# A change to a kernel

A Trainium2 kernel in Tile. Each change is traced through the code before it is run; then its result is given, and at the end why.

## The inputs

From the reference program:

~~~python
D_MODEL = 1024
BATCH = 1
SEQ = 1024
DEPTH = 2
DEC_BATCH = 8
DEC_SEQ = 4
PAST_LEN = 2048
PAGE_SIZE = 128
N_AB = (DEPTH + 1) // 2
N_ML = DEPTH // 2
A_HEADS = 8
HEAD_DIM = 64
A_WIDTH = A_HEADS * HEAD_DIM
A_BRANCHES = ((128, 1), (512, 4), (2048, 16))
A_WIN = 2048
A_STEPS = A_BRANCHES[0][0] // A_BRANCHES[0][1]
A_BLK = 128
ATTN_SCALE = HEAD_DIM ** -0.5
POOL_SIZES = (2, 4, 8, 16)
N_POOL = len(POOL_SIZES)
B_WIDTH = D_MODEL // 2
B_GROUP = B_WIDTH // N_POOL
POOL_BUF = max(POOL_SIZES) - 1
AB_IN = 3 * A_WIDTH + B_WIDTH
AB_MIX = A_WIDTH + B_WIDTH
ML_INNER = 2 * D_MODEL
ML_HEADS = 4
ML_HD = ML_INNER // ML_HEADS
ML_CONV = 4
ML_QKV_BLOCK = 4
ML_CHUNK = 64
D_FF = 4 * D_MODEL
RMS_EPS = 1e-6
LN_EPS = 1e-5
kernel_name = 'hybrid_dilated_pool_mlstm_step'
~~~

The reference program's inputs, by name, type and shape:

~~~text
x_prompt: float32 [1, 1024, 1024]
x_sample: float32 [8, 4, 1024]
cache_a_k: float32 [1, 8, 2048, 8, 64]
cache_a_v: float32 [1, 8, 2048, 8, 64]
state_pool: float32 [1, 8, 15, 512]
state_ml_C: float32 [1, 8, 4, 512, 512]
state_ml_n: float32 [1, 8, 4, 512]
state_ml_m: float32 [1, 8, 4]
state_ml_conv: float32 [1, 8, 3, 2048]
norm_mix: float32 [2, 1024]
norm_ffn: float32 [2, 1024]
norm_final: float32 [1024]
ab_w_in: float32 [1, 1024, 2048]
ab_w_pool: float32 [1, 4, 128, 128]
ab_pool_scale: float32 [1, 512]
ab_w_out: float32 [1, 1024, 1024]
ml_w_in: float32 [1, 1024, 4096]
ml_w_conv: float32 [1, 4, 2048]
ml_b_conv: float32 [1, 2048]
ml_w_q: float32 [1, 512, 4, 4]
ml_w_k: float32 [1, 512, 4, 4]
ml_w_v: float32 [1, 512, 4, 4]
ml_w_i: float32 [1, 6144, 4]
ml_b_i: float32 [1, 4]
ml_w_f: float32 [1, 6144, 4]
ml_b_f: float32 [1, 4]
ml_norm: float32 [1, 2048]
ml_skip: float32 [1, 2048]
ml_w_out: float32 [1, 2048, 1024]
ffn_w1: float32 [2, 1024, 4096]
ffn_w2: float32 [2, 4096, 1024]
~~~

## The kernel

This version passes the check below. Parts that the changes do not touch are left out, as marked.

~~~python
from contextlib import nullcontext
import numpy as np
import concourse.bass as bass
import concourse.tile as tile
from concourse import mybir
F32 = mybir.dt.float32
F32R = mybir.dt.float32r
AF = mybir.ActivationFunctionType
OP = mybir.AluOpType
PSUM = bass.MemoryType.PSUM
P = 128
D = 1024
KD = D // P
NPR = 1024
SB, ST = 8, 4
NSA = SB * ST
NT = NPR + NSA
CW = 384
# ... lines 19 to 23 left out
H, HD = 8, 64
NQT = NPR // P
# ... lines 26 to 31 left out
LC = 256
def chunks(total, width):
    return [(c, min(width, total - c)) for c in range(0, total, width)]
def weave(*steps, beat=lambda: None):
    order = sorted(((k + 0.5) / n, i) for i, (_, n) in enumerate(steps) for k in range(n))
    for _, i in order:
        next(steps[i][0], None)
        beat()
def late(n, gen):
    for _ in range(n):
        yield
    yield from gen
def steps(gen, n):
    for _ in range(n):
        next(gen, None)
def seqs(ap):
    return ap.rearrange("p (b t) -> p b t", b=SB)
class Net:
    def __init__(self, tc, a):
# ... lines 51 to 54 left out
        self.wpool = self.pool("wpool", bufs=2)
# ... lines 56 to 61 left out
        self.R = self.consts.tile([P, NT], F32, name="rstd")
# ... lines 63 to 67 left out
    def pool(self, name, bufs=1, side="left", **kw):
        cm = self.tc.tile_pool(name=name, bufs=bufs, side=side, **kw)
        p = cm.__enter__()
        self.cms.append((p, cm))
        return p
    def close(self, *pools):
        for q in pools:
            at = next(i for i, (p, _) in enumerate(self.cms) if p is q)
            self.cms.pop(at)[1].__exit__(None, None, None)
# ... lines 77 to 85 left out
    def pair(self, pool, shape, tag, bufs=1):
# ... lines 87 to 92 left out
    def wraw(self, src):
        raw = self.wpool.tile([P, 8, P], F32, name="wraw", tag="wraw", bufs=2)
        self.nc.sync.dma_start(raw, src)
        return raw
    def wparts(self, raw, n, eng, w=None):
        w = w or self.pair(self.wpool, [P, 8, P], "w", bufs=2)
        for k in chunks(8, 8 // n):
            k = slice(k[0], sum(k))
            self.split(w[0][:, k], w[1][:, k], raw[:, k], eng=eng)
        return w
    def mm3(self, ps, w, x, first=True, last=True, more=False):
        mm = self.nc.tensor.matmul
        mm(ps, w[0], x[0], start=first, stop=False, skip_group_check=more)
        mm(ps, w[0], x[1], start=False, stop=False, skip_group_check=more)
        mm(ps, w[1], x[0], start=False, stop=last, skip_group_check=more)
    def psum(self, bufs):
        self.pmm, self.tag, self.bufs = self.pool("pmm", space=PSUM), "mm", bufs
    def bank(self, width):
        return self.pmm.tile([P, 512], F32, name="mm", tag=self.tag, bufs=self.bufs)[:, :width]
    def product(self, w, x, c0, cw):
        ps = self.bank(cw)
        for _ in self.product_steps(ps, w, x, c0, cw, len(w)):
# ... lines 115 to 140 left out
    def tiles(pair, lo=0, hi=KD):
# ... lines 142 to 149 left out
    def square(self, src, m, c0, w, then=None):
# ... lines 151 to 155 left out
        else:
# ... lines 157 to 159 left out
            if m < KD - 2 or c0 + w < NT:
# ... lines 161 to 163 left out
        if m == KD - 1:
            steps = self.finish_norm(c0, w, self.parts.pop(c0))
            n = 1 if c0 + w == NT else 2
            self.after(n, lambda: (next(steps), self.after(n, lambda: then(c0, w, next(steps)) if then else next(steps))))
    def finish_norm(self, c0, n, parts, bank=None):
        nc = self.nc
        tiles = [min(t, n - P) for t, _ in chunks(n, P)]
        k = len(tiles)
        r = self.consts.tile([P, 4], F32, name="rcol", tag="rcol", bufs=2)[:, :k]
        bank = bank or (lambda: self.bank(512))
        pc = bank()
# ... lines 175 to 181 left out
        pr = bank()[:, :n]
        for i, t0 in enumerate(tiles):
            new = slice(i * P - t0, P)
# ... lines 185 to 191 left out
    def operands(self, hs, ops, k):
        tt = self.nc.vector.tensor_tensor
        def parts(i, rows):
            for c in range(2):
                self.split(ops[:, i, c, k, 0], ops[:, i, c, k, 1], hs[:, rows, c * CS:(c + 1) * CS])
                yield
        yield from parts(slice(0, 3), slice(1, 4))
# ... lines 199 to 203 left out
        yield from parts(slice(3, 7), slice(0, 4))
    def left_operands(self, raw, s):
# ... lines 206 to 208 left out
        def slot(srcs):
            self.wn ^= 1
            n = srcs.shape[1]
            w = self.wpool.tile([P, 2, 4, P], F32R, name="w", tag=f"w{self.wn}", bufs=2)
# ... lines 213 to 226 left out
    def down(self, x, de, ops, sums, take):
# ... lines 228 to 235 left out
        for mp in range(4):
            acc, out = {}, {}
            order = iter(self.ORDER)
            for n in range(4 * mp, 4 * mp + 4):
                prepare(n + 3)
                for w in ready.pop(0):
                    i = next(order)
                    for c in range(2):
                        if i == 0:
                            acc[c] = self.bank(CS)
# ... lines 246 to 255 left out
    def ffn(self, layer, x, xg, fed, plain=0, beside=None):
        nc, a = self.nc, self.a
        fp = self.pool("ffn", side="right")
        hs = [fp.tile([P, 4, HT], F32, name="hs0"), self.hs]
        rows = [[t[:, 2 * i:2 * i + 2].rearrange("p b t -> p (b t)") for i in range(2)] for t in hs]
        row0, row1 = (t.rearrange("p b t -> p (b t)") for t in hs)
        self.yo = [row0[:, i * 2 * CW:(i + 1) * 2 * CW].rearrange("p (k t) -> p k t", k=2) for i in range(2)]
        sums = [row1[:, i * 8 * P:(i + 1) * 8 * P].rearrange("p (s k c) -> p s k c", s=4, k=2) for i in range(2)]
# ... lines 264 to 276 left out
        def up(j, steps=iter(()), each=None):
            for i in range(2):
                w = self.wparts(take(), 1, nc.gpsimd)
                for c0, cw in CH:
                    ps = self.product(self.tiles(w), self.tiles(xg), c0, cw)
                    r = rows[j][i][:, c0:c0 + cw]
                    nc.vector.scalar_tensor_tensor(r, ps, 0.0, self.R[:, c0:c0 + cw], op0=OP.max, op1=OP.mult)
                    nc.scalar.activation(r, r, AF.Square)
                    next(steps, None)
# ... lines 286 to 289 left out
        def first():
            for i in range(2):
                for c0, cw in CH:
                    parts(i, rows[0][i][:, c0:c0 + cw], c0, cw)
# ... lines 294 to 298 left out
        if plain:
            pp = self.pool("plain", side="right")
            self.beside = beside = beside(pp)
            for f in range(plain):
                h = [self.pair(pp, [P, NT], "h", bufs=4) for _ in range(4)]
# ... lines 304 to 307 left out
            for _ in beside:
                pass
            self.close(pp)
        sp = self.pool("strassen", side="right")
# ... lines 312 to 315 left out
        h = [[flat[:, (2 * i + l) * NT:(2 * i + l + 1) * NT] for l in range(2)] for i in range(4)]
        wt = [[flat[:, 8 * NT + (2 * i + l) * 8 * P:][:, :8 * P].rearrange("p (k c) -> p k c", c=P) for l in range(2)] for i in range(2)]
        de = self.pool("de", space=PSUM)
# ... lines 319 to 323 left out
        up(1, first(), 2)
# ... lines 325 to 327 left out
        self.close(de, sp, fp)
    def project_into(self, x, unit, xs, fed=None, first=None, pool=None):
        cut = isinstance(xs, dict)
        for mps in ((0, 1, 2, 3),) if pool else ((0,), (1,), (2, 3)) if fed or cut else ((0,), (1,), (2,), (3,)):
            w = {mp: self.tiles(first.pop(0) if first else self.wunit(unit(mp), (pool[mp] if isinstance(pool, list) else pool) if mp < 2 else None))
# ... lines 333 to 341 left out
    def project(self, m, evac):
        w = self.tiles(self.wunit(self.a["ab_w_in"][m]))
        for c0, cw in CH:
            ps = self.bank(cw)
            yield from self.product_steps(ps, w, self.tiles(self.xg), c0, cw, 2)
            evac(c0, cw, ps)
    def outs(self, p):
        nc, a, ap = self.nc, self.a, self.ap
        own = self.own[p % 2]
        q, k = ([own.tile([P, NPR], F32R, name=f"{n}{hh}", tag=f"{n}{hh}") for hh in range(2)] for n in "qk")
        if p < 2:
            kl = own.tile([P, 2, NPR], F32R, name="kl", tag="w2" if p else "kl")
# ... lines 354 to 361 left out
        def halves(o, r, c0, cw):
            e = min(c0 + cw, NPR)
            for hh in range(2):
                own, other = (slice(i * HD, i * HD + HD) for i in (hh, 1 - hh))
                nc.scalar.activation(o[hh][own, c0:e], r[own, :e - c0], AF.Copy)
                yield r[own, :e - c0], o[hh][own, c0:e].bitcast(F32), o[hh][other, c0:e], own, e
        def q_out(c0, cw, ps):
            r = raw(cw)
            nc.vector.scalar_tensor_tensor(r, ps, HD ** -0.5, self.R[:, c0:c0 + cw], op0=OP.mult, op1=OP.mult)
            for src, hi, rest, _, _ in halves(q, r, c0, cw):
                nc.vector.tensor_tensor(rest, src, hi, op=OP.subtract)
            if c0 + cw == NT:
                s = r[:, cw - NSA:].rearrange("p (b t) -> p b t", t=ST)
                for hh in range(2):
                    rows = slice(hh * HD, hh * HD + HD)
                    o = self.qb[rows, p].rearrange("p b (t h) -> p b t h", h=H)
                    nc.gpsimd.tensor_copy(o[:, :, :, 2 * p + hh], s[rows])
        def k_out(c0, cw, ps):
# ... lines 380 to 382 left out
            for hh, (src, hi, rest, own, e) in enumerate(halves(k, r, c0, cw)):
                nc.gpsimd.tensor_copy(rest, hi)
                nc.vector.tensor_tensor(kl[hh][own, c0:e], src, hi, op=OP.subtract)
            if c0 + cw == NT:
                nc.gpsimd.tensor_copy(self.ks[:, p], r[:, cw - NSA:])
        def v_out(c0, cw, ps):
# ... lines 389 to 391 left out
            n = min(c0 + cw, NPR) - c0
# ... lines 393 to 398 left out
            g = slice(c0 // P, (c0 + n) // P)
# ... lines 400 to 404 left out
    def softmax(self, pool, pr, scores, mask):
        nc = self.nc
        st = pool.tile([P, 6], F32, name="st", tag="st", bufs=4)
        for i, (s, c0, c1) in enumerate(scores):
# ... lines 409 to 412 left out
        nc.scalar.activation(pr, pr, AF.Exp, bias=st[:, 3:4], accum_out=st[:, 4:5])
        nc.vector.reciprocal(st[:, 5:6], st[:, 4:5])
        nc.vector.tensor_scalar(pr, pr, st[:, 5:6], None, op0=OP.mult)
    def attend(self):
        nc, ap = self.nc, self.ap
        def scores(p, hh, i):
            q, k, kl, _ = self.qkv[p]
            n = (i + 1) * P
            ss = []
            for c0, cw in chunks(n, 512):
# ... lines 423 to 427 left out
            self.softmax(ap, pr, ss, self.mask[:, NPR - n:])
# ... lines 429 to 480 left out
        c0, cw = CH[c]
        sums = self.prs[c % 2][:, :2 * cw].rearrange("p (m t) -> p m t", m=2)
# ... lines 483 to 501 left out
    def begin(self):
        nc = self.nc
        def unit(m, w=None):
            raw = self.wpool.tile([P, 8, P], F32, name="wraw", tag="wraw", bufs=2)
# ... lines 506 to 515 left out
        for c, (c0, cw) in enumerate(CH):
            done = []
            for i, w in enumerate(ws):
                ps = self.bank(cw) if i < 2 else self.pat.tile([P, 512], F32, name="s", tag="s", bufs=3)[:, :cw]
                steps(self.product_steps(ps, w, self.tiles(self.xg), c0, cw, 8), 1)
# ... lines 521 to 526 left out
            for ps, (_, f) in zip(done, outs):
                f(c0, cw, ps)
    def attention(self):
        self.ap = self.pool("attn", side="right")
        self.pat = self.pool("pat", space=PSUM)
        self.own = [self.pool("pair", side="right"), self.ap]
        self.mask = self.ap.tile([P, NPR], F32, name="mask")
# ... lines 534 to 538 left out
        self.close(self.own[0])
        kp = self.pool("cache", side="right")
        self.uin = self.pool("uin")
        pmm = self.pmm
        scores = self.sample_scores(kp, lambda: [pmm.tile([P, 512], F32, name="mm", tag="mm", bufs=2)[:, :w] for w in (512, NSLOT - 512)])
        self.pmm, self.tag, self.bufs = self.pat, "s", 3
# ... lines 545 to 547 left out
        steps(scores, 1)
        self.close(kp, self.pat, self.ap, pmm)
# ... lines 550 to 567 left out
    def sample_values(self, sp):
# ... lines 569 to 571 left out
        for g in range(2):
# ... lines 573 to 584 left out
            for kt in range(8):
# ... lines 586 to 588 left out
                for b4 in range(4):
                    rows = slice(32 * b4, 32 * b4 + 32)
                    nc.tensor.matmul(po[rows], prt[:P if kt < 7 else NSA, kt, rows], vc[:, b4] if kt < 7 else self.vs,
# ... lines 592 to 599 left out
            for hh in range(2):
                rows = slice(hh * HD, (hh + 1) * HD)
                nc.vector.tensor_copy(ao[rows], pa[rows, :, hh])
            c0 = NPR + g * 16
            nc.sync.dma_start(self.att[:, :, c0:c0 + 16].rearrange("a p t -> p a t"), ao)
    def pool_input(self, g):
        nc, W = self.nc, PB + NPR
# ... lines 607 to 610 left out
        def enter(c0, cw, ps):
            e = min(c0 + cw, NPR) - c0
            nc.vector.tensor_tensor(U[:, PB + c0:PB + c0 + e], ps[:, :e], self.R[:, c0:c0 + e], op=OP.mult)
            if e < cw:
                nc.vector.tensor_tensor(us[:, :, PB:], seqs(ps[:, e:]), seqs(self.R[:, NPR:]), op=OP.mult)
# ... lines 616 to 621 left out
    def pool_mixer(self, up, b):
# ... lines 623 to 631 left out
        W = PB + NPR
        def group(g):
# ... lines 634 to 636 left out
            def out(c0, cw, ps):
                if enter:
                    enter(c0, cw, ps)
                e = min(c0 + cw, NPR) - c0
# ... lines 641 to 643 left out
                for _ in range(g + 1):
# ... lines 645 to 648 left out
                if c0 == 0:
                    i = lead
                    first = cur[:, lead:2 * lead]
                    nc.vector.tensor_tensor(first, first, corr[:, :lead], op=OP.mult)
                    nc.vector.tensor_tensor(first, first, U[:, PB:PB + lead], op=OP.subtract)
                ph = [t[:, :cw] for t in self.pair(up, [P, CW], "ph", bufs=3)]
# ... lines 655 to 660 left out
                self.split(ph[0][:, :e], ph[1][:, :e], cur[:, lead:lead + e])
                if e < cw:
                    self.split(seqs(ph[0][:, e:]), seqs(ph[1][:, e:]), cs)
                self.after(4, lambda f=mapped: f(c0, cw, ph))
            def mapped(c0, cw, ph, g=g):
                ps = self.bank(cw)
                self.mm3(ps, [t[:, g] for t in wp], ph)
# ... lines 668 to 671 left out
        for g, other in ((2, 3), (1, None), (0, None)):
            other = group(other) if other else iter(())
            for i, _ in enumerate(group(g)):
# ... lines 675 to 680 left out
    def open_stream(self):
        self.sp = self.pool("sums")
        self.hs = self.sp.tile([P, 4, HT], F32, name="hs")
        sums = self.hs.rearrange("p b t -> p (b t)")
        self.ss, self.sq = sums[:, :NT], [sums[:, NT + i * CW:NT + (i + 1) * CW] for i in range(2)]
        self.xp = self.pool("xp")
        self.x = self.xp.tile([P, KD, NT], F32, name="x")
# ... lines 688 to 690 left out
    def even_layer(self):
        nc, a, tc = self.nc, self.a, self.tc
        dram = self.dram = self.pool("dram", space=bass.MemoryType.DRAM)
        self.att = dram.tile([4, P, NT], F32, name="att")
        keep = self.pool("keep", side="right")
# ... lines 696 to 701 left out
        self.xgp = self.pool("xg0")
        self.xg = self.pair(self.xgp, [P, KD, NT], "xg")
        self.attention()
        self.psum(4)
        hl = self.pool("hl", side="right")
        b = [self.pair(hl, [P, NT], "hl", bufs=4) for _ in range(4)]
        self.pss = self.pool("pss", space=PSUM)
        sv = self.pool("values", side="right")
        up = self.pool("means")
        weave((self.pool_mixer(up, b), 40), (late(2, self.sample_values(sv)), 19))
        self.close(up, self.uin, sv, self.pss)
# ... lines 713 to 715 left out
        self.project_into(self.x, lambda mp: a["ab_w_out"][1, mp], b[::-1], first=w)
        ain = self.pool("ain", side="right")
        ar = [ain.tile([P, NT], F32, name="ar", tag="ar", bufs=4) for _ in range(4)]
        al = [self.pair(hl, [P, NT], "hl", bufs=4) for _ in range(4)]
        for p in range(4):
            nc.sync.dma_start(ar[p], self.att[p])
        for c0, cw in CH:
# ... lines 723 to 726 left out
        self.close(ain, hl, keep, self.pmm)
        self.psum(4)
    def gate_weights(self, gp, wif, gw, m):
# ... lines 730 to 732 left out
        ps = self.bank(16)
# ... lines 734 to 737 left out
    def up_project(self, keep):
        nc, a = self.nc, self.a
        ph = self.pool("phase1", side="right")
        self.psum(3)
        pgp = self.pool("pgate", space=PSUM)
        pgate = pgp.tile([P, 512], F32, name="pgate")
        gws = [ph.tile([P, 2, 32], F32, name=f"gw{i}") for i in range(2)]
        for t in gws:
            nc.gpsimd.memset(t, 0.0)
        pv = self.pool("pv", space=PSUM)
        hsel = ph.tile([36, 4, P], F32, name="hself")
        nc.sync.dma_start(hsel, a["hsel"])
        nc.gpsimd.tensor_copy(self.hsel, hsel)
        wif = ph.tile([P, 3, 16, 8], F32, name="wif")
        nc.sync.dma_start(wif, a["w_if"])
        conv0 = ph.tile([P, 16, SB, 3], F32, name="conv0")
        nc.sync.dma_start(conv0, a["state_conv"])
        pconv = ph.tile([P, 16, 3], F32, name="pconv")
        sconv = ph.tile([P, 16, SB, 3], F32, name="sconv")
        W = 3 + NPR
        n = W + SB * 7
        def project(m):
            w = self.tiles(self.wunit(a["ml_w_in"][m]))
            ext = ph.tile([P, n], F32, name="ext", tag="ext", bufs=2)
# ... lines 762 to 764 left out
            for c0, cw in CH:
                ps = self.bank(cw)
                yield from self.product_steps(ps, w, self.tiles(self.xg), c0, cw, 2)
                self.tick()
                e = min(c0 + cw, NPR)
                nc.vector.tensor_tensor(ext[:, 3 + c0:3 + e], ps[:, :e - c0], self.R[:, c0:e], op=OP.mult)
                if e < c0 + cw:
                    nc.vector.tensor_tensor(es[:, :, 3:], seqs(ps[:, e - c0:]), seqs(self.R[:, NPR:]), op=OP.mult)
            gw = gws[m % 2]
            self.gate_weights(ph, wif, gw, m)
            xh = self.pair(ph, [P, NT], "xm")
            xs = es[:, :, 3:]
            self.split(xh[0][:, :NPR], xh[1][:, :NPR], ext[:, 3:W], eng=nc.gpsimd)
            self.split(seqs(xh[0][:, NPR:]), seqs(xh[1][:, NPR:]), xs, eng=nc.gpsimd)
            nc.gpsimd.tensor_copy(pconv[:, m], ext[:, W - 3:W])
            nc.gpsimd.tensor_copy(sconv[:, m], es[:, :, 4:])
            ca = ph.tile([P, n], F32, name="ca", tag="ca", bufs=2)
            o = n - 3
            k = self.chan[:, m]
            nc.vector.tensor_scalar(ca[:, :o], ext[:, :o], k[:, 0:1], k[:, 4:5], op0=OP.mult, op1=OP.add)
            for j in (1, 2, 3):
                nc.vector.scalar_tensor_tensor(ca[:, :o], ext[:, j:j + o], k[:, j:j + 1], ca[:, :o], op0=OP.mult, op1=OP.add)
            sg = ph.tile([P, n], F32, name="sg", tag="sg")
            nc.scalar.activation(sg[:, :o], ca[:, :o], AF.Sigmoid)
            nc.vector.tensor_tensor(ca[:, :o], ca[:, :o], sg[:, :o], op=OP.mult)
            nc.sync.dma_start(self.cad[m], ca[:, :NPR])
            cs = seqs(ca[:, W:])[:, :, :ST]
            nc.gpsimd.tensor_copy(seqs(self.cas[:, m]), cs)
            self.made = m, gw, xh, ((1, ext[:, 3:W], xs), (0, ca[:, :NPR], cs))
        def follow(m, gw, xh, streams):
            wv = ph.tile([P, P], F32, name="wv", tag="wv", bufs=2)
            nc.sync.dma_start(wv, a["w_v"][m])
            wp = ph.tile([P, 2, P], F32R, name="wvp", tag="wvp", bufs=2)
            self.split(wp[:, 0], wp[:, 1], wv)
            vt = ph.tile([P, NQT, P], F32, name="vt", tag="vt", bufs=2)
            cols = slice(m * P, (m + 1) * P)
            def natural(out, t0, n, w):
                ps = pv.tile([P, 2, 2, P], F32, name="pv", tag="pv", bufs=2)[:w, :n]
                for j in range(n):
                    hi, lo = (t[:, t0 + j * P:t0 + j * P + w] for t in xh)
                    nc.tensor.matmul(ps[:, j].rearrange("p s c -> p (s c)"), hi, wp.rearrange("p s c -> p (s c)"), start=True, stop=False,
                                     skip_group_check=True)
                    nc.tensor.matmul(ps[:, j, 0], lo, wp[:, 0], start=False, stop=True, skip_group_check=True)
                half = ph.tile([P, 2, P], F32, name="half", tag="half", bufs=2)[:w, :n]
                nc.scalar.activation(half, ps[:, :, 1], AF.Copy)
                nc.vector.tensor_tensor(out, ps[:, :, 0], half, op=OP.add)
            for g in range(4):
                natural(vt[:, 2 * g:2 * g + 2], 2 * g * P, 2, P)
                yield
            nc.sync.dma_start(self.vd[:NPR, cols].rearrange("(j p) c -> p j c", p=P), vt)
            vs = ph.tile([NSA, 1, P], F32, name="vst", tag="vst", bufs=2)
            natural(vs, NPR, 1, NSA)
            nc.sync.dma_start(self.vd[NPR:, cols], vs[:, 0])
            yield
            for s, prompt, samples in streams:
                for i in range(4):
                    nc.tensor.matmul(pgate[32 * i:32 * i + 32, :LC], gw[:, s], prompt[:, i * LC:(i + 1) * LC], start=m == 0 and s == 1,
                                     stop=m == 15 and s == 0, skip_group_check=True)
                yield
            for i, (s, _, samples) in enumerate(streams):
                nc.tensor.matmul(pgate[32 * i:32 * i + 32, LC:LC + NSA], gw[:, s], samples, start=False, stop=m == 15,
                                 skip_group_check=True)
            yield
        def outer(m):
            w = self.tiles(self.wunit(a["ml_w_in"][16 + m]))
            so = self.sop.tile([P, NT], F32, name="so", tag="so")
            for c0, cw in CH:
                ps = self.product(w, self.tiles(self.xg), c0, cw)
                nc.vector.tensor_tensor(so[:, c0:c0 + cw], ps, self.R[:, c0:c0 + cw], op=OP.mult)
                if c0 + cw == NT:
                    nc.scalar.activation(so, so, AF.Sigmoid)
                    nc.sync.dma_start(self.sod[m], so[:, :NPR])
                    nc.gpsimd.tensor_copy(self.sos[:, m], so[:, NPR:])
                yield
        rest = (None for m in range(16) for _ in outer(m))
        left = 15
        for m in range(16):
            weave((project(m), 13), *([(late(3, follow(*self.made)), 11)] if m else []))
            if m:
                steps(rest, (48 - left) * m // 15 - (48 - left) * (m - 1) // 15)
            else:
                self.close(self.sp)
                self.sop = self.pool("sop")
        steps(rest, 3)
        steps(follow(*self.made), 8)
        nc.sync.dma_start(a["o_pconv"], pconv)
        nc.sync.dma_start(a["o_sconv"], sconv)
# ... lines 852 to 881 stand in the diff
        g8 = gp.tile([P, NT], F32, name="g8")
        nc.scalar.activation(g8[:, :LC], pgate[:, :LC], AF.Copy)
        nc.scalar.activation(g8[:64, LC:LC + NSA], pgate[:64, LC:LC + NSA], AF.Copy)
        ig, lf, mx = (gp.tile([4, NT], F32, name=n) for n in ("ig", "lf", "mx"))
        bs = g8[:4]
        comb = gp.tile([P, 36], F32, name="comb")
        nc.sync.dma_start(comb, a["comb"])
        bias = gp.tile([36, 1], F32, name="bif")
        nc.sync.dma_start(bias, a["b_if"])
        m0 = gp.tile([4, SB], F32, name="m0")
        nc.sync.dma_start(m0, a["state_m"])
        Q = gp.tile([P, NT], F32, name="Q")
        nc.gpsimd.memset(Q, 1.0)
# ... lines 895 to 915 stand in the diff
            if t:
                tt(bss[:, :, t], bss[:, :, t - 1], lfs[:, :, t], op=OP.add)
            tt(mxs[:, :, t], mxs[:, :, t - 1] if t else m0, lfs[:, :, t], op=OP.add)
            tt(mxs[:, :, t], mxs[:, :, t], igs[:, :, t], op=OP.max)
        nc.sync.dma_start(a["o_pm"], mx[:, NPR - 1:NPR])
# ... lines 921 to 930 stand in the diff
        nc.gpsimd.tensor_copy(prev[0][:, 1:], mx[:, :NPR].rearrange("p (c t) -> p c t", t=LC)[:, :-1, LC - 1])
        nc.gpsimd.tensor_copy(prev[1], m0)
        sc = gp.tile([4, 12], F32, name="sc")
        at = 0
        for (cols, n, L), pm in zip(groups, prev):
            uv, wv = (r[:, cols].rearrange("p (c t) -> p c t", t=L) for r in (u, w))
            q0, q1 = (Q[i:i + 4, cols].rearrange("p (c t) -> p c t", t=L) for i in (0, 32))
            tt(q0, uv, pm[:, :, None].to_broadcast([4, n, L]), op=OP.add)
            tt(q1, wv, uv[:, :, L - 1:].to_broadcast([4, n, L]), op=OP.add)
            tt(sc[:, at:at + n], uv[:, :, L - 1], pm, op=OP.add)
            at += n
        nc.vector.tensor_scalar(Q[64:68], mx, -1.0, None, op0=OP.mult)
        nc.vector.tensor_copy(Q[96:100], w)
        yield
        self.nat = keep.tile([P, 9, 4, 4], F32, name="nat")
        for g0 in (0, 4, 8):
            ps = self.bank(512)
            k = min(4, 9 - g0)
            rows = P if g0 < 8 else NSA
            for j in range(k):
                t0 = (g0 + j) * P
                nc.tensor.transpose(ps[:rows, j * P:(j + 1) * P], Q[:, t0:t0 + rows], self.ident)
            pq = ps[:rows, :k * P].rearrange("p (j q r) -> p j q r", q=4, r=32)
            for j in range(k):
                nc.scalar.activation(self.nat[:rows, g0 + j, :3], pq[:, j, :3, :4], AF.Exp)
            nc.scalar.activation(self.nat[:rows, g0:g0 + k, 3], pq[:, :, 3, :4], AF.Copy)
        ps = self.bank(48)
        for h in range(4):
            nc.tensor.matmul(ps[:, h * 12:(h + 1) * 12], self.hsel[:4, h].bitcast(F32), sc, start=True, stop=True)
        nc.scalar.activation(self.sc, ps.rearrange("p (h c) -> p h c", h=4), AF.Exp)
        self.scn = keep.tile([SB, 4], F32, name="scn")
        ps = self.bank(4)
        nc.tensor.transpose(ps[:SB], sc[:, 4:], self.ident[:4, :4])
        nc.scalar.activation(self.scn, ps[:SB], AF.Exp)
    def xbank(self):
        return self.px.tile([P, 512], F32, name="x", tag="x", bufs=3)
# ... lines 967 to 973 stand in the diff
        v = hp.tile([P, 4], F32, name="lv", tag="lv", bufs=2)[:rows]
        sts = []
        for s, (num, den, em) in enumerate(parts):
            st = hp.tile([P, 16], F32, name="ln", tag="ln", bufs=4)[:rows]
            sts.append(st)
            for i in range(2):
                nc.vector.bn_stats(st[:, 6 * i:6 * i + 6], num[:, i])
            nc.vector.scalar_tensor_tensor(st[:, 14:15], den, -1.0, den, op0=OP.mult, op1=OP.max)
            nc.vector.bn_aggr(st[:, 12:14], st[:, :12])
            nc.vector.tensor_tensor(st[:, 14:15], st[:, 14:15], em, op=OP.max)
            nc.vector.tensor_tensor(st[:, 15:16], st[:, 14:15], st[:, 14:15], op=OP.mult)
            nc.vector.scalar_tensor_tensor(v[:, s:s + 1], st[:, 15:16], 1e-5, st[:, 13:14], op0=OP.mult, op1=OP.add)
        nc.gpsimd.tensor_tensor(v[:, 2:2 + n], v[:, :n], self.mhalf[:rows, :n], op=OP.pow)
        yield
        for s, (st, (num, _, _)) in enumerate(zip(sts, parts)):
            nc.vector.scalar_tensor_tensor(st[:, 14:15], st[:, 12:13], -1.0, v[:, 2 + s:3 + s], op0=OP.mult, op1=OP.mult)
            nc.scalar.activation(hns[s].rearrange("p (s e) -> p s e", s=2), num, AF.Identity, scale=v[:, 2 + s:3 + s], bias=st[:, 14:15])
        yield
    def gated(self, h, hn, rows, sca, so, dst):
        nc = self.nc
        pt = self.xbank() if self.px else self.bank(512)
        for d in range(4):
            nc.tensor.transpose(pt[:, d * rows:(d + 1) * rows], hn[:, d * P:(d + 1) * P], self.ident[:rows, :rows])
        for d in range(4):
            nc.vector.scalar_tensor_tensor(sca[:, d], pt[:, d * rows:(d + 1) * rows], self.chan[:, 4 * h + d, 6:7], sca[:, d],
                                           op0=OP.mult, op1=OP.add)
        nc.gpsimd.tensor_tensor(sca, sca, so, op=OP.mult)
        nc.sync.dma_start(dst.rearrange("d p t -> p d t"), sca)
    def head_load(self, h, c):
        nc, hx = self.nc, self.hx
        heads = slice(4 * h, 4 * h + 4)
        ca = self.ho.tile([P, 4, LC], F32, name="ca", tag="ca", bufs=3)
        nc.sync.dma_start(ca, self.cad[heads, :, c * LC:(c + 1) * LC].rearrange("d p t -> p d t"))
        raws = []
        for i in range(2 if c == 0 else 0):
            raws.append(hx.tile([P, 4, P], F32, name="wqk", tag="wqk", bufs=2))
            nc.sync.dma_start(raws[-1], self.a["w_qk"][i, h])
        yield
        ch = self.pair(hx, [P, 4, LC], "ch")
        with self.tc.issue_after(self.mark.ins) if self.mark else nullcontext():
            for d, eng in ((slice(0, 2), nc.vector), (slice(2, 4), nc.gpsimd)):
                self.split(ch[0][:, d], ch[1][:, d], ca[:, d], eng=eng)
            if raws:
                self.wqk = [self.pair(hx, [P, 4, P], f"wp{i}") for i in range(2)]
            for w, raw in zip(self.wqk, raws):
                self.split(w[0], w[1], raw, eng=nc.gpsimd)
        self.loaded[4 * h + c] = ca, ch
        yield
    def head_chunk(self, h, c):
        nc, hx = self.nc, self.hx
        t0 = c * LC
        ca, ch = self.loaded.pop(4 * h + c)
        q, k = self.pair(hx, [P, 4, LC], "q", bufs=2), self.pair(hx, [P, 4, LC], "k")
        kf = hx.tile([P, 4, LC], F32, name="kf", tag="kf")
        for w in self.wqk:
            for d2 in (0, 2):
                ps = self.xbank().rearrange("p (d t) -> p d t", d=2)
                for d in range(2):
                    self.mm3(ps[:, d], [t[:, d2 + d] for t in w], [t[:, d2 + d] for t in ch])
                if w is self.wqk[0]:
                    self.split(q[0][:, d2:d2 + 2], q[1][:, d2:d2 + 2], ps)
                else:
                    f, hi, lo = (t[:, d2:d2 + 2] for t in (kf, *k))
                    nc.scalar.activation(f, ps, AF.Copy, scale=MHD ** -0.5)
                    nc.vector.tensor_copy(hi, f)
                    nc.vector.tensor_tensor(lo, f, hi.bitcast(F32), op=OP.subtract)
                yield
        def values():
            va = self.vaug[(4 * h + c) % 2]
            for r in range(2):
                vr = self.hc.tile([P, 512], F32, name="vr", tag="vr", bufs=2)
                nc.sync.dma_start(vr, self.vd[t0 + r * P:t0 + (r + 1) * P, h * MHD:(h + 1) * MHD])
                self.split(*(t[:, r, :, :256] for t in va), vr.rearrange("p (s e) -> p s e", s=2), eng=nc.gpsimd)
            return va
        va = self.hc and values()
        hb = self.hb
        ub = self.xbank()[:, :LC]
        nc.tensor.matmul(ub, self.hsel[:, h], self.urow[:, t0:t0 + LC], start=True, stop=True)
        e = hb.tile([P, 384], F32, name="e", tag="e")
        w0, w1 = (self.nat[:, 2 * c + r, 3, h:h + 1] for r in range(2))
        nc.vector.tensor_tensor(e[:, :P], ub[:, :P], self.causal, op=OP.add)
        nc.vector.tensor_tensor(e[:, LC:], ub[:, P:], self.causal, op=OP.add)
        nc.scalar.activation(e[:, P:LC], ub[:, P:], AF.Exp, bias=w0)
        nc.scalar.activation(e[:, :P], e[:, :P], AF.Exp, bias=w0)
        nc.scalar.activation(e[:, LC:], e[:, LC:], AF.Exp, bias=w1)
        yield
        ps = self.xbank()
        for r, o, s0 in ((0, ps[:, :LC], 0), (1, ps[:, LC:384], P)):
# ... lines 1062 to 1064 left out
        A = self.pair(hb, [P, 384], "A", bufs=2)
        self.split(A[0], A[1], e, eng=nc.gpsimd)
        yield
        kn = self.pair(hb, [P, 2, MHD], "kn")
        for r in range(2):
            ps = self.xbank().rearrange("p (d c) -> p d c", d=4)
# ... lines 1071 to 1082 left out
    def head_out(self, h, c):
        nc, hp = self.nc, self.hc
# ... lines 1085 to 1123 left out
        for s in range(2):
            num = self.ho.tile([P, 2, 258], F32, name="num", tag="num", bufs=2)
            for half in range(2):
                ps = self.nbank()[:, :258]
                for r in range(s + 1):
                    b0 = LC if r else s * P
# ... lines 1130 to 1137 left out
    def head_end(self, h, c):
        nums, sca = self.nums.pop(4 * h + c)
        so = self.ho.tile([P, 4, LC], F32, name="so", tag="so")
        self.nc.sync.dma_start(so, self.sod[4 * h:4 * h + 4, :, c * LC:(c + 1) * LC].rearrange("d p t -> p d t"))
        hns = [self.ho.tile([P, 512], F32, name="hn", tag="hn", bufs=2) for _ in range(2)]
        yield from self.normalise([(num[:, :, :256], num[:, 0, 256:257], self.nat[:, 2 * c + s, 2, h:h + 1]) for s, num in enumerate(nums)],
                                  P, hns)
        for s, hn in enumerate(hns):
            cols = slice(c * LC + s * P, c * LC + (s + 1) * P)
            self.gated(h, hn, P, sca[:, :, s * P:(s + 1) * P], so[:, :, s * P:(s + 1) * P], self.yd[4 * h:4 * h + 4, :, cols])
            yield
    def sample_heads(self):
        nc, a, hp = self.nc, self.a, self.hc
        qk = [self.hb.tile([P, 16, NSA], F32, name=f"sqk{i}") for i in range(2)]
        for h in range(4):
            ps = [self.sbank()[:, :P] for _ in range(2)]
            for i in range(2):
                raw = self.hx.tile([P, 4, P], F32, name="wqk", tag="wqk", bufs=2)
# ... lines 1156 to 1174 left out
                ahead.append(hp.tile([P, 4, MHD], F32, name="c0", tag="c0", bufs=3))
# ... lines 1176 to 1179 left out
        for h in range(4):
            heads = slice(4 * h, 4 * h + 4)
# ... lines 1182 to 1187 left out
            nc.sync.dma_start(vs, self.vd[NPR:, h * MHD:(h + 1) * MHD])
# ... lines 1189 to 1192 left out
            ps = self.sbank()
# ... lines 1194 to 1197 left out
            ps = self.sbank()
# ... lines 1199 to 1211 left out
            ub = self.sbank()
            nc.tensor.matmul(ub[:NSA, :NSA], self.hsel[:, h, :NSA], self.urow[:, NPR:], start=True, stop=True)
            e = hp.tile([NSA, NSA], F32, name="se", tag="se")
            nc.vector.tensor_tensor(e, ub[:NSA, :NSA], smask, op=OP.add)
            nc.scalar.activation(e, e, AF.Exp, bias=nat[:, 3])
            yield
            ps = self.sbank()
# ... lines 1219 to 1225 left out
            ps = self.sbank()
# ... lines 1227 to 1230 left out
            acc = self.px.tile([P, 512], F32, name="acc", tag="acc", bufs=1)
# ... lines 1232 to 1242 left out
            ps = self.sbank()
            nc.tensor.matmul(ps[:NSA], self.fold, four, start=True, stop=True)
            nc.scalar.activation(num, ps[:NSA], AF.Copy, scale=nat[:, 0])
            yield
            ps = self.sbank()
            nc.tensor.matmul(ps[:NSA], e3, v3, start=True, stop=True)
            nc.vector.tensor_tensor(num, ps[:NSA], num, op=OP.add)
            yield
            ps = self.sbank()
            nc.tensor.matmul(ps[:NSA, :1], e, self.ones[:NSA, :1], start=True, stop=True)
            nc.vector.scalar_tensor_tensor(st[:, 1:2], st[:, 0:1], nat[:, 0], ps[:NSA, :1], op0=OP.mult, op1=OP.add)
            hn = hp.tile([NSA, MHD], F32, name="shn", tag="svs")
            yield from self.normalise([(num.rearrange("p (s e) -> p s e", s=2), st[:, 1:2], nat[:, 2])], NSA, [hn])
            sca = hp.tile([P, 4, NSA], F32, name="ssca", tag="ssca", bufs=1)
            for d in range(4):
                nc.scalar.activation(sca[:, d], self.cas[:, 4 * h + d], AF.Copy, scale=self.chan[:, 4 * h + d, 5:6])
            self.gated(h, hn, NSA, sca, self.sos[:, heads], self.yd[heads, :, NPR:])
            yield
    def memories(self, fp):
        nc, a = self.nc, self.a
        pool = self.pool("pc", space=PSUM)
        def place(t, i):
            return t[i // 2 % SB, i // 16].rearrange("(d p) e -> p d e", p=P)[:, i % 2 * 2:i % 2 * 2 + 2]
        def load(i):
            ahead.append(fp.tile([P, 2, MHD], F32, name="c0", tag="c0", bufs=4))
            nc.sync.dma_start(ahead[-1], place(a["state_C"], i))
        ahead = []
        for i in range(3):
            load(i)
        for i in range(8 * SB):
            h, b = i // 16, i // 2 % SB
            if i % 16 == 0:
                w3 = fp.tile([96, MHD], F32, name="w3", tag="w3")
                nc.sync.dma_start(w3, self.wvd[h, :, 0])
                v3f = fp.tile([96, MHD], F32, name="v3f", tag="v3f")
                v3 = fp.tile([96, MHD], F32R, name="v3", tag="v3")
                nc.sync.dma_start(v3f, self.wvd[h, :, 1])
                nc.vector.tensor_copy(v3, v3f)
            if i % 2 == 0:
                wb = fp.tile([96, MHD], F32R, name="wb", tag="wb", bufs=3)
                nc.scalar.activation(wb, w3, AF.Copy, scale=self.rows3[:, b:b + 1])
            c0 = ahead.pop(0)
            for d in range(2):
                ps = pool.tile([P, 512], F32, name="pc", tag="pc", bufs=2)
                nc.tensor.matmul(ps, wb[:, (i % 2 * 2 + d) * P:(i % 2 * 2 + d + 1) * P], v3, start=True, stop=True)
                nc.vector.scalar_tensor_tensor(c0[:, d], c0[:, d], self.sc[:, h, 4 + b:5 + b], ps, op0=OP.mult, op1=OP.add)
                yield
            nc.sync.dma_start(place(a["o_sC"], i), c0)
            if i + 3 < 8 * SB:
                load(i + 3)
        yield
        self.close(pool)
    def mlstm(self, first):
        nc, a = self.nc, self.a
        hc = self.hc = self.pool("heads_c")
        self.vaug = [self.pair(hc, [P, 2, 2, 258], f"va{i}") for i in range(2)]
        for hi, lo in self.vaug:
            for t, c0, value in ((hi, 256, 1.0), (hi, 257, 0.0), (lo, 256, 0.0), (lo, 257, 0.0)):
                nc.gpsimd.memset(t[:, :, :, c0:c0 + 1].bitcast(F32), value)
        self.pn = hc.tile([P, 4, 4], F32, name="pn")
        steps(first, 5)
        load = self.head_load(0, 1)
        steps(load, 1)
        steps(first, 4)
        steps(load, 1)
        samples = self.sample_heads()
        order = [(h, c) for h in range(4) for c in range(4)]
        self.nums = {}
        for i, t in enumerate(order):
            side = [(late(4, self.head_chunk(*order[i + 1])), 13)] if i < 15 else []
            if i < 14:
                side.append((late(12, self.head_load(*order[i + 2])), 14))
            if i:
                side.append((self.head_end(*order[i - 1]), 8))
            if i == 15:
                wr = self.ho.tile([P, 8, P], F32, name="wr", tag="ca", bufs=3)
                nc.sync.dma_start(wr, a["ml_w_out"][0, 0])
            weave((self.head_out(*t), 18 if t[1] else 14), (samples, 5), *side, beat=self.tick)
        steps(samples, 200)
        self.settle()
        ys = [(0, self.ho.tile([P, 4, LC], F32, name="y0", tag="ca", bufs=3)), (LC, self.ho.tile([P, 4, CW - LC], F32, name="y1", tag="y1"))]
# ... lines 1324 to 1330 stand in the diff
        nc, a = self.nc, self.a
        ds = {n: self.dram.tile(s, F32, name=n) for n, s in (
            ("cad", [16, P, NPR]), ("sod", [16, P, NPR]), ("vd", [NT, 16 * P]), ("yd", [16, P, NT]), ("xd", [P, KD, NT]),
            ("wvd", [4, 96, 2, MHD]))}
        self.cad, self.sod, self.vd, self.yd, xd, self.wvd = (ds[n] for n in ("cad", "sod", "vd", "yd", "xd", "wvd"))
        for c0, cw in CH:
            nc.sync.dma_start(xd[:, :, c0:c0 + cw], self.x[:, :, c0:c0 + cw])
        self.close(self.xp, self.pmm)
        keep = self.pool("keep1", side="right")
        self.chan = keep.tile([P, 16, 7], F32, name="chan")
        nc.sync.dma_start(self.chan, a["chan"])
        self.hsel = keep.tile([36, 4, P], F32R, name="hsel")
        self.causal = keep.tile([P, P], F32, name="causal")
        nc.sync.dma_start(self.causal, a["causal"])
        self.cas, self.sos = (keep.tile([P, 16, NSA], F32, name=n) for n in ("cas", "sos"))
        left, wr, early = self.mlstm(self.up_project(keep))
        self.wpool = self.pool("wpool2", bufs=2)
        self.psum(6)
        self.open_stream()
        yp = self.pool("yin")
        for i in range(5):
            self.after(i + 1, lambda: next(left, None))
        for h in range(4):
            w = [self.wunit(a["ml_w_out"][h, 0]) if h else self.wparts(wr, 2, nc.vector)]
            ys = {}
            for c0, cw in CH:
                if c0 + cw == NT:
                    w.append(self.wunit(a["ml_w_out"][h, 1]))
                y = [z[:, :, :cw] for z in self.pair(yp, [P, 4, CW], "yh", bufs=4)]
                if h or c0:
                    t = yp.tile([P, 4, CW], F32, name="yr", tag="yr", bufs=2)[:, :, :cw]
                    nc.sync.dma_start(t, self.yd[4 * h:4 * h + 4, :, c0:c0 + cw].rearrange("d p t -> p d t"))
                    got = [(0, t)]
                else:
                    got = early
                for d in ([[0], [1], [2], [3]] if h == 0 else [range(4)]):
                    d = slice(d[0], d[-1] + 1)
                    for t0, t in got:
                        self.split(*(z[:, d, t0:t0 + t.shape[2]] for z in y), t[:, d])
                ys[c0] = self.tiles(y, 0, 4)
            if h == 0:
                self.load_stream(xd)
            self.project_into(self.x, lambda mp: a["ml_w_out"][h, mp], ys,
                              (lambda m, c0, cw: self.feed(self.x[:, m, c0:c0 + cw], self.xg, 3, m, c0, cw)) if h == 3 else None, w)
            if h == 0:
                self.close(self.ho, keep)
                self.xgp = self.pool("xg2", side="right")
                self.xg = self.pair(self.xgp, [P, KD, NT], "xg")
        self.close(yp)
    def last(self, m, c0, cw):
        nc = self.nc
        self.square(self.x[:, m, c0:c0 + cw], m, c0, cw, self.write_out)
    def write_out(self, c0, cw, pr):
        nc = self.nc
        end = c0 + cw == NT
        def two(k):
            self.nyo += 1
            y = self.yo[self.nyo % 3][:, :, :cw]
            for i in range(2):
                x, gain = self.x[:, k + i, c0:c0 + cw], self.gains[:, 4, k + i:k + i + 1]
                if end and k >= KD - 2:
                    nc.scalar.activation(y[:, i], x, AF.Copy, scale=gain)
                    nc.gpsimd.tensor_tensor(y[:, i], y[:, i], self.R[:, c0:c0 + cw], op=OP.mult)
                else:
                    nc.vector.scalar_tensor_tensor(y[:, i], x, gain, pr if end else self.R[:, c0:c0 + cw], op0=OP.mult, op1=OP.mult)
            nc.sync.dma_start(self.a["o_y"][:, k:k + 2, c0:c0 + cw], y)
        for k in range(0, KD, 2):
            if end:
                two(k)
            else:
                self.after(k, lambda k=k: two(k))
    def run(self):
        self.even_layer()
        self.ffn(0, self.x, self.xg, lambda m, c0, cw: self.feed(self.x[:, m, c0:c0 + cw], self.xg, 2, m, c0, cw))
        self.odd_layer()
        self.ffn(1, self.x, self.xg, self.last, 3, self.memories)
        self.close(*[p for p, _ in self.cms[::-1]])
def lay(i):
# ... lines 1409 to 1414 left out
    def cols(w):
        return c(w.reshape(8, P, -1, P).transpose(2, 1, 0, 3))
    def rows(w):
        return c(w.reshape(-1, 4, P, 4, 2, P).transpose(0, 3, 2, 4, 1, 5)).reshape(-1, 4, P, 8, P)
    o["ab_w_in"] = cols(i["ab_w_in"][0])
    wo = i["ab_w_out"][0].reshape(2, 4, P, 1024)
    o["ab_w_out"] = rows(np.stack([wo[0], wo[1, ::-1]]).reshape(1024, 1024))
    o["ffn_w1"] = np.stack([cols(w) for w in i["ffn_w1"]])
    o["ffn_w2"] = np.stack([rows(w) for w in i["ffn_w2"]])
# ... lines 1424 to 1454 left out
    o["ml_w_in"] = cols(i["ml_w_in"][0])
    o["ml_w_out"] = rows(i["ml_w_out"][0])
# ... lines 1457 to 1470 left out
    comb = np.zeros((P, 36), np.float32)
    for r in range(P):
        if r % 32 < 8:
            comb[r, r % 4 + (32 if r % 8 > 3 else 0)] = 1
    o["comb"] = comb
# ... lines 1476 to 1526 left out
~~~

## The check

Each version is built for the chip and then run in the instruction-level simulator with its race detector on. The run must end, and the outputs must be finite and agree with the reference within bounds. A version can fail by a data race, a semaphore race, a deadlock, NaN or inf, wrong values, a read of memory that it has not written, or a refusal by the build. The simulator fills memory that was never written with NaN and refuses most reads of bytes that still belong to an earlier tile. Tile gives a tile its slot at its first write; tiles of one tag take their slots in the order in which the code first writes them, while other ready work may be reordered; a deadlock over slots is found when the kernel is built. The race detector takes semaphore waits and drains, with what follows from them, as order. Queue order serves between TensorE's matmuls and transposes, except in the row-tile case below; on another engine it does not order a compute instruction's write after an earlier compute instruction's read, whatever the distance. It also counts as data races, when nothing orders them, two engines on one PSUM bank and 32-partition quadrant, reads included; two matmuls from different row tiles of one tiling mode into one bank and quadrant; and two Pool instructions in which different Q7 cores both read or both write the same 16 partitions, the cores being counted from each operand's start partition. A wait on an engine's compute instruction covers its earlier compute instructions. Most reads of SBUF or PSUM bytes last written under another tensor's name are refused, padding included.

## Change 1, to the kernel above

~~~diff
--- before.py
+++ after.py
@@ -852,30 +852,29 @@
         gp = self.pool("gates")
         gates = self.gates(keep, gp, pgate)
         next(gates)
-        self.close(pv, pgp, self.pmm, ph)
-        self.px = self.pmm = self.pool("px", bufs=2, space=PSUM)
-        self.tag, self.bufs = "nq", 3
+        self.close(pv, pgp, ph)
+        self.px = self.pool("px", side="right", space=PSUM)
         self.ho, self.hx = (self.pool(n, side="right") for n in ("heads_o", "heads_x"))
         self.hc = None
         self.chunk, self.loaded, self.mark = {}, {}, None
         steps(self.head_load(0, 0), 2)
         steps(rest, 1)
-        steps(gates, 1)
         first = self.head_chunk(0, 0)
-        for _ in range(4):
+        for i in range(7):
+            steps(gates, 1)
             steps(rest, 1)
-            steps(first, 1)
-        steps(rest, 2)
+            steps(first, 1 if i < 4 else 0)
+        steps(rest, 1)
         steps(gates, 1)
         steps(rest, 1)
-        steps(gates, 1)
         self.close(gp)
         self.hb = self.pool("heads_b", side="right")
         for _ in range(4):
             steps(rest, 1)
             steps(first, 1)
         steps(rest, 16)
-        self.close(self.sop, self.xgp, self.wpool)
+        self.close(self.sop, self.xgp, self.wpool, self.pmm)
+        self.pq = self.pool("pq", space=PSUM)
         return first
     def gates(self, keep, gp, pgate):
         nc, a = self.nc, self.a
@@ -895,21 +894,24 @@
         self.urow = keep.tile([36, NT], F32R, name="urow")
         nc.gpsimd.memset(self.urow.bitcast(F32), 0.0)
         yield
-        for c0 in range(0, NT, LC):
-            rows, cols = (slice(c0 // 8, c0 // 8 + 32), slice(0, LC)) if c0 < NPR else (slice(0, 64), slice(LC, LC + NSA))
-            cw = cols.stop - cols.start
-            ps = self.bank(cw)
-            nc.tensor.matmul(ps[:36], comb[rows], g8[rows, cols], start=True, stop=True)
-            nc.scalar.activation(ig[:, c0:c0 + cw], ps[:4], AF.Identity, bias=bias[:4])
-            nc.scalar.activation(lf[:, c0:c0 + cw], ps[32:36], AF.Identity, bias=bias[32:36])
+        for c0, n in chunks(NT, 2 * LC):
+            ps = self.xbank()[:, :n]
+            for t, cw in chunks(n, LC):
+                rows, cols = (slice((c0 + t) // 8, (c0 + t) // 8 + 32), slice(0, LC)) if c0 < NPR else (slice(0, 64), slice(LC, LC + NSA))
+                nc.tensor.matmul(ps[:36, t:t + cw], comb[rows], g8[rows, cols], start=True, stop=True)
+            nc.scalar.activation(ig[:, c0:c0 + n], ps[:4], AF.Identity, bias=bias[:4])
+            nc.scalar.activation(lf[:, c0:c0 + n], ps[32:36], AF.Identity, bias=bias[32:36])
         nc.vector.scalar_tensor_tensor(mx, lf, -1.0, lf, op0=OP.mult, op1=OP.max)
         nc.scalar.activation(mx, mx, AF.Exp, scale=-1.0)
         nc.scalar.activation(mx, mx, AF.Ln, bias=1.0)
         nc.vector.scalar_tensor_tensor(lf, lf, 0.0, mx, op0=OP.min, op1=OP.subtract)
+        yield
         tt = nc.vector.tensor_tensor
         for c0 in range(0, NPR, LC):
             nc.vector.tensor_tensor_scan(bs[:, c0:c0 + LC], Q[:4, c0:c0 + LC], lf[:, c0:c0 + LC], 0.0, OP.mult, OP.add)
+        yield
         nc.vector.tensor_tensor_scan(mx[:, :NPR], lf[:, :NPR], ig[:, :NPR], 0.0, OP.add, OP.max)
+        yield
         igs, lfs, bss, mxs = (seqs(r[:, NPR:]) for r in (ig, lf, bs, mx))
         nc.vector.tensor_copy(bss[:, :, 0], lfs[:, :, 0])
         for t in range(ST):
@@ -921,10 +923,12 @@
         sm = gp.tile([4, SB], F32, name="sm")
         nc.gpsimd.tensor_copy(sm, mxs[:, :, ST - 1])
         nc.sync.dma_start(a["o_sm"], sm)
+        yield
         w, u = ig, lf
         tt(w, ig, bs, op=OP.subtract)
         tt(u, bs, mx, op=OP.subtract)
         self.split(self.urow[:4], self.urow[32:36], u)
+        yield
         groups = [(slice(0, NPR), NPR // LC, LC), (slice(NPR, NT), SB, ST)]
         prev = [gp.tile([4, n], F32, name=f"prev{i}") for i, (_, n, _) in enumerate(groups)]
         nc.gpsimd.memset(prev[0][:, :1], 0.0)
@@ -967,7 +971,7 @@
     def sbank(self):
         return self.px.tile([P, 512], F32, name="xs", tag="xs", bufs=1)
     def nbank(self):
-        return self.px.tile([P, 512], F32, name="nq", tag="nq", bufs=3)
+        return self.pq.tile([P, 512], F32, name="nq", tag="nq", bufs=3)
     def normalise(self, parts, rows, hns=None):
         nc, hp = self.nc, self.ho
         n = len(parts)
@@ -1324,7 +1328,7 @@
         for c0, t in ys:
             nc.sync.dma_start(t, self.yd[:4, :, c0:c0 + t.shape[2]].rearrange("d p t -> p d t"))
         nc.sync.dma_start(a["o_pn"], self.pn)
-        self.close(hc, self.hb, self.hx, self.px)
+        self.close(hc, self.hb, self.hx, self.px, self.pq)
         self.px = None
         return self.head_end(3, 3), wr, ys
     def odd_layer(self):
~~~

### Trace

1. The hunks in order.
- Hunk 1, `up_project`: `self.pmm` (tag "mm", 3 slots from `self.psum(3)`) stays open past `self.close(pv, pgp, ph)`. `px` becomes its own PSUM pool on the right side. `self.tag, self.bufs` stay "mm", 3. The `gates` generator is stepped 7 + 1 times instead of 3. `pmm` closes with `wpool`, and a new PSUM pool `pq` opens.
- Hunk 2, `gates`: the combine loop runs over `chunks(NT, 2 * LC)`. It takes one `self.xbank()` tile (tag "x", 3 slots) per 512 columns, with two matmuls into it and one pair of activations. Three `yield`s are added.
- Hunk 3: two more `yield`s, after the `o_sm` DMA and after the split into `self.urow`.
- Hunk 4: `nbank` draws tag "nq" (3 slots) from `pq`.
- Hunk 5: `mlstm` also closes `pq`.

2. The combine loop before the change, with NT = 1056 and LC = 256. c0 = 0, 256, 512, 768 gave `rows` 0:32, 32:64, 64:96, 96:128. c0 = 1024 gave rows 0:64. Each trip called `self.bank(cw)`, so each matmul wrote a PSUM tile of its own.

3. The combine loop after the change. `chunks(1056, 512)` = (0, 512), (512, 512), (1024, 32).
- c0 = 0: `ps` is one [128, 512] fp32 tile, 2 KiB per partition, which is one bank. For t = 0, `rows` = 0:32 and the output is `ps[:36, 0:256]`. For t = 256, `rows` = 32:64 and the output is `ps[:36, 256:512]`.
- c0 = 512: for t = 0, rows 64:96. For t = 256, rows 96:128. Both go into one new tile.
- c0 = 1024: one matmul, rows 0:64, `g8[0:64, 256:288]`, output `ps[:36, 0:32]`.
The indices pick the same pieces of `g8` as before. The widths given to `ig[:, c0:c0 + n]` match `ps[:4]` at 512, 512 and 32.

4. Do the two matmuls of a trip sit in different row tiles? The line is `nc.tensor.matmul(ps[:36, t:t + cw], comb[rows], g8[rows, cols], start=True, stop=True)`. Both operands span 32 partitions. They start at partition 0 and then 32 in the first trip, and at 64 and then 96 in the second. The Trainium skill, page "TensorE: Matmul & The Clock Gate", states that the row position of a tile follows the start partition of `lhsT` and `rhs`. It also states that K = 32 matmuls in distinct row groups run concurrently. Both matmuls have K = 32 and M = 36, so they share a tiling mode and differ only in row tile.

5. Do they share a bank and quadrant? Both outputs lie in the same tile, on partitions 0 to 35, which covers quadrants 0 and 1 of one bank. The columns are disjoint (0:256 and 256:512). The Trainium skill, page "PSUM — Partial Sum Buffer", says that a different address in the same bank and quadrant still collides. It says that two TensorE writes from different row tiles of one tiling mode into one bank and quadrant raise the collision error, and that software must synchronise them.

6. Does anything order the second matmul after the first has completed? They are neighbours on TensorE, with no instruction between them in the inner loop. The activations come only after the loop over `t`. The inputs `comb` and `g8[:, :LC]` are written in the first segment, before either matmul, so the second matmul waits on nothing that follows the first. Tile gives two TensorE instructions into one bank queue order only. The check does not accept queue order across row tiles. A reordered instruction placed between them would not supply a wait on the first matmul by design of any printed line. The pair at c0 = 0 is a data race on the bank, and the pair at c0 = 512 repeats it.

7. The written-bits. The second `start=True` clears the bits of the whole bank on quadrants 0 and 1, but not the data. The first group ended with `stop=True` and nothing accumulates onto columns 0:256 afterwards, so the values survive. Because that group is closed before the next one starts, the two groups are never open together.

8. PSUM banks. Before the first close: mm 3 + pgate 1 + pv 2 = 6, since each pv tile is 2·2·128·4 = 2048 bytes. After `self.close(pv, pgp, ph)`: mm 3, plus `px` with x 3, xs 1 and acc 1, gives 8. After `pmm` closes: px 5 + `pq` 3 = 8. The old `px` held nq 3 + x 3 + xs 1 + acc 1 = 8, which agrees with this count. Any further tag of `px` in the omitted parts of `head_out` and `sample_heads` is not visible. The printed tags fit exactly.

9. Generator counts. Segment 0 runs at `next(gates)`. The yields after it fall after the softplus (1), the `bs` scans (2), the `mx` scan (3), `o_sm` (4), the `urow` split (5) and `Q` (6). Trips i = 0 to 5 run these. Trip i = 6 runs the tail (`nat`, `sc`, `scn`) to the end. The eighth `steps(gates, 1)` finds the generator exhausted and `next(gen, None)` absorbs it. All uses of `gp` come before `self.close(gp)`.

10. `first` advances 4 times for i = 0 to 3, which are the four projection steps (2 weights × 2 values of `d2`). Its fifth step reads `self.urow`, `self.nat` and `self.hb`. It runs in the later `for _ in range(4)` loop, after segment 5, the tail and `self.hb = self.pool(...)`. Those reads have their writers earlier in program order.

11. `rest` has 48 steps (16 × 3 chunks, with CW = 384). The main loop spends 33, then 3. After that the old code spent 1 + 4 + 2 + 1 + 4 + 16 = 28 and the new code spends 1 + 7 + 1 + 1 + 4 + 16 = 30, against 12 remaining. It is drained before `self.close(self.sop, self.xgp, self.wpool, self.pmm)`, so no `self.bank` call from it follows the close.

12. Later users of `self.bank`. `gated` picks `self.xbank()` while `self.px` is set. After `self.px = None`, the leftover `head_end(3, 3)` runs after `self.psum(6)`, which opens a fresh `pmm`. `nbank` is first called in `head_out`, after `pq` exists. Any `self.bank` call in the omitted lines of the heads cannot be seen.

13. Slots of tag "x". The three gate tiles take the three slots and each is freed by its two activations, which depend only on their matmuls and on `bias`. The first tile of `head_chunk` then waits for the first of them to be freed. No cycle forms. In the tail, "mm" tiles alternate with those of `outer`, and each is read out right after its matmuls.

14. Closing order. The left PSUM side now holds `pmm` alone and then `pq`, and `px` sits on the right. `pq` takes the banks that `pmm` freed, and Tile's release of those tiles comes before its first writes.

15. Weighing. Space fits at exactly 8 banks, and the counts, indices and slot order close. The fault left standing is that of steps 4 to 6: two K = 32 matmuls from row tiles 0 and 32 write one bank with only queue order between them. It follows from the printed lines and is met at the first trip of the combine loop. A refusal by the build would come earlier, but no printed line produces one. The forecast is a data race in the form of a PSUM bank conflict.

Verdict before the run: it fails with a data race (chance of passing: 7 in 100).

### Result

The version failed with a data race.

~~~text
PsumBankConflict: PSUM bank conflict (core 0): PE WRITE(x_15788) and the earlier PE WRITE(x_15788) both use PSUM bank 3, partitions 0-31, and nothing orders them: the earlier instruction is PE instruction #10116 and engine PE is only synchronized with PE instructions through #10095. PSUM collision: two Tensor Engine matmuls from different row tiles (stationary operands at SBUF partitions 0 and 32, tiling mode 32x64) write the same PSUM bank quadrant (partitions 0-35 and 0-35) without ordering. The PE array runs different row tiles of one tiling mode concurrently; on trn2 this is NRT error 1004 (PSUM_COLLISION) at 4 or more fp32 columns per matmul and silently wrong sums at 1-2 columns.
Prior Instruction I-15789 :  PE Matmult wait:S[DVE_49]>=1699 out=[dt.float32@x_15788_set:[[512, 36], [1, 256]]] in=[dt.float32@g8_15707_set:[[1056, 32], [1, 256]], dt.float32@comb_15713_set:[[36, 32], [1, 36]]] start_tensor_calc=True stop_tensor_calc=True tile_size=(32, 64) tile_position=(0, 0) 
Current Instruction I-15790 :  PE Matmult out=[dt.float32@x_15788_set+256:[[512, 36], [1, 256]]] in=[dt.float32@g8_15707_set+33792:[[1056, 32], [1, 256]], dt.float32@comb_15713_set+1152:[[36, 32], [1, 36]]] start_tensor_calc=True stop_tensor_calc=True tile_size=(32, 64) tile_position=(32, 0)  update:S[PE_49]+=2
~~~

## Trying a fix

Steps 4 to 6 found this fault: instructions I-15789 and I-15790 are the two `comb` matmuls at row tiles 0 and 32, both writing `x_15788` in bank 3. A repair can order them; placing each piece's activations after its matmul does so and keeps the shared tile.

~~~diff
--- before.py
+++ after.py
@@ -900,6 +900,6 @@
                 rows, cols = (slice((c0 + t) // 8, (c0 + t) // 8 + 32), slice(0, LC)) if c0 < NPR else (slice(0, 64), slice(LC, LC + NSA))
                 nc.tensor.matmul(ps[:36, t:t + cw], comb[rows], g8[rows, cols], start=True, stop=True)
-            nc.scalar.activation(ig[:, c0:c0 + n], ps[:4], AF.Identity, bias=bias[:4])
-            nc.scalar.activation(lf[:, c0:c0 + n], ps[32:36], AF.Identity, bias=bias[32:36])
+                nc.scalar.activation(ig[:, c0 + t:c0 + t + cw], ps[:4, t:t + cw], AF.Identity, bias=bias[:4])
+                nc.scalar.activation(lf[:, c0 + t:c0 + t + cw], ps[32:36, t:t + cw], AF.Identity, bias=bias[32:36])
         nc.vector.scalar_tensor_tensor(mx, lf, -1.0, lf, op0=OP.mult, op1=OP.max)
         nc.scalar.activation(mx, mx, AF.Exp, scale=-1.0)
~~~

Tile serialises two engines on one bank of a tensor, so the second matmul waits for the activations, which waited for the first matmul. The second `start=True` clears bits only, after columns 0:256 are read. No tile, slot or byte is added. The risks are that disjoint columns receive no such wait, or that the earlier race hid a fault in the new pools. Tile serialises two engines on one bank of a tensor, and step 8 counts exactly 8 banks, so neither weighs much. Chance of passing: 88 in 100.

The patched version passed the check.

The run confirms that the patch cures the race: the second matmul of a tile now follows the first piece's activations, which waited for its matmul. It was not run on a chip. The shared tile stays, but the single pair of activations per 512 columns is given up, and the two matmuls of a tile can no longer overlap. Separate PSUM tiles per piece would be another place to mend.

## Why change 1 failed

The rule stands in the check and the message: queue order does not order matmuls from different row tiles of one tiling mode into one bank and quadrant. In the kernel before the change each trip took its own tile with `ps = self.bank(cw)`.

A chip would be harmed too (not run): the Trainium skill, page "PSUM — Partial Sum Buffer", reports error 1004 for such a pair at 4 or more fp32 columns, and each matmul writes 256.

The trace in hindsight. Steps 4 to 6 decided it, on the indices of step 3. Step 13 is wrong that the "mm" tiles of the tail alternate with those of `outer`: the tail has no `yield`, so its five `self.bank` tiles come in a row between two steps of `rest`. This did not bear on the result. The repeat at c0 = 512 was not reported by a run; the patched version orders that pair too. Its pass settles the doubts over a refusal by the build: the banks fit and no slot deadlock formed. Steps 8 and 12 rested on left-out lines of `head_out` and `sample_heads`, and step 11 took three chunks for `CH`, whose definition is left out.

To carry over. When a change packs several matmuls with fewer than 128 contraction rows into one PSUM tile, compare the start partitions of their operands: different row tiles of one tiling mode that write one bank and quadrant with only queue order between them race, even with disjoint columns; separate PSUM tiles, a wait or an explicit drain cure it.
